# A change to a kernel

A Trainium2 kernel in Tile for eight cores. Each change is traced through the code before it is run; then its result is given, and at the end why.

## The reference

~~~python
import jax, jax.numpy as jnp
from jax import lax
import numpy as np
D_MODEL = 2048
BATCH = 1
SEQ = 512
DEPTH = 1
CONV_GROUPS = 8
CONV_WIDTH = D_MODEL // 2
CONV_K = 3
SGU_GROUPS = 8
SGU_WIDTH = D_MODEL // 2
SGU_GROUP_DIM = SGU_WIDTH // SGU_GROUPS
CHUNK = 128
N_BRANCH = 2
BRANCH_WIDTH = CONV_WIDTH
D_IN = 3 * CONV_WIDTH + 2 * SGU_WIDTH + N_BRANCH * D_MODEL
N_EXPERT_GROUPS = 4
EXPERTS_PER_GROUP = 8
N_EXPERTS = N_EXPERT_GROUPS * EXPERTS_PER_GROUP
TOP_K = 2
D_EXPERT = D_MODEL // 4
MOE_BLOCK = 128
EPS = 1e-6
kernel_name = "hybrid_conv_sgu_hmoe_block"
def rmsnorm(x, g):
    xf = x.astype(jnp.float32)
    y = xf * lax.rsqrt(jnp.mean(xf * xf, axis=-1, keepdims=True) + EPS)
    return (y * g.astype(jnp.float32)).astype(x.dtype)
def layernorm(x, g, b):
    xf = x.astype(jnp.float32)
    mu = jnp.mean(xf, axis=-1, keepdims=True)
    xc = xf - mu
    var = jnp.mean(xc * xc, axis=-1, keepdims=True)
    y = xc * lax.rsqrt(var + EPS)
    return (y * g.astype(jnp.float32) + b.astype(jnp.float32)).astype(x.dtype)
def hybrid_mixer(xn, w_in, b_gate, conv_w, ln_v_g, ln_v_b, sgu_w, sgu_b, w_branch, w_out):
    bsz, s, _ = xn.shape
    proj = xn @ w_in
    c_pre, b_post, xa, z, gates = jnp.split(
        proj, [CONV_WIDTH, 2 * CONV_WIDTH, 3 * CONV_WIDTH, 3 * CONV_WIDTH + 2 * SGU_WIDTH], axis=-1)
    xc = c_pre * xa
    xp = jnp.pad(xc, ((0, 0), (CONV_K - 1, 0), (0, 0)))
    conv = conv_w[0] * xp[:, 0:s]
    for k in range(1, CONV_K):
        conv = conv + conv_w[k] * xp[:, k:k + s]
    y_a = b_post * conv
    z = jax.nn.gelu(z)
    u, v = jnp.split(z, 2, axis=-1)
    v = layernorm(v, ln_v_g, ln_v_b)
    v = v.reshape(bsz, s // CHUNK, CHUNK, SGU_GROUPS, SGU_GROUP_DIM)
    causal = jnp.tril(jnp.ones((CHUNK, CHUNK), dtype=bool))
    ws = jnp.where(causal[None], sgu_w, jnp.zeros_like(sgu_w))
    mixed = jnp.einsum('gts,bnsgc->bntgc', ws, v) + sgu_b.T[:, :, None]
    y_b = u * mixed.reshape(bsz, s, SGU_WIDTH)
    branches = jnp.stack([y_a, y_b], axis=2)
    br = jnp.einsum('bsrw,rwd->bsrd', branches, w_branch)
    g = jax.nn.sigmoid(gates + b_gate).reshape(bsz, s, N_BRANCH, D_MODEL)
    merged = jnp.sum(g * br, axis=2)
    return merged @ w_out
def hier_moe(xn, router_g, router_g_b, router_e, router_e_b, w_gate, w_up, w_down):
    bsz, s, d = xn.shape
    n = bsz * s
    xt = xn.reshape(n, d)
    g_logits = (xt @ router_g + router_g_b).astype(jnp.float32)
    g_prob = jax.nn.softmax(g_logits, axis=-1)
    g_idx = jnp.argmax(g_logits, axis=-1)
    g_w = jnp.take_along_axis(g_prob, g_idx[:, None], axis=1)[:, 0]
    e_logits = (xt @ router_e + router_e_b).astype(jnp.float32).reshape(n, N_EXPERT_GROUPS, EXPERTS_PER_GROUP)
    e_sel = jnp.take_along_axis(e_logits, g_idx[:, None, None], axis=1)[:, 0]
    e_prob = jax.nn.softmax(e_sel, axis=-1)
    top_w, top_i = lax.top_k(e_prob, TOP_K)
    top_w = top_w / jnp.sum(top_w, axis=-1, keepdims=True)
    expert_id = (g_idx[:, None] * EXPERTS_PER_GROUP + top_i).astype(jnp.int32)
    weight = (g_w[:, None] * top_w).astype(xt.dtype)
    a = n * TOP_K
    flat_e = expert_id.reshape(a)
    flat_tok = jnp.repeat(jnp.arange(n, dtype=jnp.int32), TOP_K)
    flat_w = weight.reshape(a)
    order = jnp.argsort(flat_e)
    sorted_e = flat_e[order]
    counts = jnp.bincount(flat_e, length=N_EXPERTS).astype(jnp.int32)
    start = jnp.cumsum(counts) - counts
    padded = (counts + MOE_BLOCK - 1) // MOE_BLOCK * MOE_BLOCK
    pad_end = jnp.cumsum(padded)
    pad_start = pad_end - padded
    rank = jnp.arange(a, dtype=jnp.int32) - start[sorted_e]
    dest = pad_start[sorted_e] + rank
    p = -(-a // MOE_BLOCK) * MOE_BLOCK + N_EXPERTS * MOE_BLOCK
    buf_tok = jnp.zeros((p,), jnp.int32).at[dest].set(flat_tok[order])
    buf_w = jnp.zeros((p,), xt.dtype).at[dest].set(flat_w[order])
    n_blocks = p // MOE_BLOCK
    block_e = jnp.minimum(
        jnp.searchsorted(pad_end, jnp.arange(n_blocks, dtype=jnp.int32) * MOE_BLOCK, side='right'),
        N_EXPERTS - 1)
    xb = xt[buf_tok].reshape(n_blocks, MOE_BLOCK, d)
    def expert_block(args):
        xblk, e = args
        h = jax.nn.silu(xblk @ w_gate[e]) * (xblk @ w_up[e])
        return h @ w_down[e]
    yb = lax.map(expert_block, (xb, block_e))
    y = jax.ops.segment_sum(yb.reshape(p, d) * buf_w[:, None], buf_tok, num_segments=n)
    return y.reshape(bsz, s, d)
def setup_float32(seed: int = 0) -> dict:
    key = jax.random.key(0)
    ks = jax.random.split(key, 24)
    def nrm(k, shape, scale):
        return jax.random.normal(k, shape, jnp.float32) * scale
    d = D_MODEL
    return {
        "x": nrm(ks[0], (BATCH, SEQ, d), 1.0),
        "norm1_g": 1.0 + nrm(ks[1], (DEPTH, d), 0.02),
        "w_in": nrm(ks[2], (DEPTH, d, D_IN), d ** -0.5),
        "b_gate": nrm(ks[3], (DEPTH, N_BRANCH * d), 0.02),
        "conv_w": nrm(ks[4], (DEPTH, CONV_K, CONV_WIDTH), CONV_K ** -0.5),
        "ln_v_g": 1.0 + nrm(ks[5], (DEPTH, SGU_WIDTH), 0.02),
        "ln_v_b": nrm(ks[6], (DEPTH, SGU_WIDTH), 0.02),
        "sgu_w": nrm(ks[7], (DEPTH, SGU_GROUPS, CHUNK, CHUNK), CHUNK ** -0.5),
        "sgu_b": 1.0 + nrm(ks[8], (DEPTH, SGU_GROUPS, CHUNK), 0.02),
        "w_branch": nrm(ks[9], (DEPTH, N_BRANCH, BRANCH_WIDTH, d), BRANCH_WIDTH ** -0.5),
        "w_out": nrm(ks[10], (DEPTH, d, d), d ** -0.5),
        "norm2_g": 1.0 + nrm(ks[11], (DEPTH, d), 0.02),
        "router_g": nrm(ks[12], (DEPTH, d, N_EXPERT_GROUPS), d ** -0.5),
        "router_g_b": nrm(ks[13], (DEPTH, N_EXPERT_GROUPS), 0.01),
        "router_e": nrm(ks[14], (DEPTH, d, N_EXPERTS), d ** -0.5),
        "router_e_b": nrm(ks[15], (DEPTH, N_EXPERTS), 0.01),
        "w_gate": nrm(ks[16], (DEPTH, N_EXPERTS, d, D_EXPERT), d ** -0.5),
        "w_up": nrm(ks[17], (DEPTH, N_EXPERTS, d, D_EXPERT), d ** -0.5),
        "w_down": nrm(ks[18], (DEPTH, N_EXPERTS, D_EXPERT, d), D_EXPERT ** -0.5),
        "final_g": 1.0 + nrm(ks[19], (d,), 0.02),
    }
def reference_float32(x, norm1_g, w_in, b_gate, conv_w, ln_v_g, ln_v_b, sgu_w, sgu_b, w_branch, w_out,
              norm2_g, router_g, router_g_b, router_e, router_e_b, w_gate, w_up, w_down, final_g):
    h = x
    for l in range(DEPTH):
        h = h + hybrid_mixer(rmsnorm(h, norm1_g[l]), w_in[l], b_gate[l], conv_w[l], ln_v_g[l], ln_v_b[l],
                             sgu_w[l], sgu_b[l], w_branch[l], w_out[l])
        h = h + hier_moe(rmsnorm(h, norm2_g[l]), router_g[l], router_g_b[l], router_e[l], router_e_b[l],
                         w_gate[l], w_up[l], w_down[l])
    return rmsnorm(h, final_g)
_drawn_inputs = setup_float32
def setup_float32(seed=0):
    import zlib
    import numpy as np
    out = dict(_drawn_inputs(seed))
    spreads = {}
    factors = {'b_gate': 3.573,
     'ln_v_g': 18.981,
     'ln_v_b': 21.524,
     'sgu_b': 14.431,
     'router_g_b': 17.749,
     'router_e_b': 22.021,
     'final_g': 8.479,
     'norm2_g': 4.738}
    for name, (base, spread) in spreads.items():
        noise = np.random.default_rng([zlib.crc32(name.encode()), seed]).standard_normal(out[name].shape)
        drawn = base * np.exp(spread * noise) if base else spread * noise
        out[name] = __import__('jax').numpy.asarray(drawn.astype(out[name].dtype))
    for name, factor in factors.items():
        out[name] = (out[name] * factor).astype(out[name].dtype)
    return out
def setup_inputs():
    return {k: jnp.asarray(v).astype(jnp.bfloat16) for k, v in setup_float32(0).items()}
def reference(**inputs):
    out = reference_float32(**{k: v.astype(jnp.float32) for k, v in inputs.items()})
    return jax.tree.map(lambda v: v.astype(jnp.bfloat16), out)
~~~

## The kernel

This version passes the check below. Parts that the changes do not touch are left out, as marked.

~~~python
import concourse.bass as bass
from concourse import mybir
from concourse.masks import make_identity
F32 = mybir.dt.float32
BF = mybir.dt.bfloat16
F16 = mybir.dt.float16
I32 = mybir.dt.int32
U32 = mybir.dt.uint32
AF = mybir.ActivationFunctionType
OP = mybir.AluOpType
AX = mybir.AxisListType
G = [list(range(8))]
KB = 1024
EPS = 1e-6
SC = 2.0 ** -6
ALL = ("core_a", "core_b", "hbm")
def input_shard_spec():
    return {
# ... lines 19 to 21 left out
        "w_branch": (None, None, None, ALL),
        "w_out": (None, None, ALL),
        "sgu_w": (None, ALL, None, None),
        "sgu_b": (None, ALL, None),
        "ln_v_g": (None, ALL),
        "ln_v_b": (None, ALL),
        "conv_w": (None, None, ALL),
    }
def kernel(tc, ins, outs):
    nc = tc.nc
    pid = nc.partition_id()
    V, S, T, P = nc.vector, nc.scalar, nc.tensor, nc.gpsimd
    ybuf = nc.dram_tensor("ybuf", [4, 8, 4, 128, 256], BF)
    loads = []
    def load(out, in_, depth=3, eng=None, after=None):
        d = (eng or nc.sync).dma_start(out=out, in_=in_)
        if depth and len(loads) >= depth:
            tc.add_manual_dep(
                d.ins, loads[-depth].ins.name,
                mybir.DependencyInfo(mybir.DependencyClass.Sync, mybir.DependencyReason.DATA),
                reason="bound the loads in flight")
        if after is not None:
            tc.add_manual_dep(
                d.ins, after.ins.name,
                mybir.DependencyInfo(mybir.DependencyClass.Sync, mybir.DependencyReason.DATA),
                reason="leave the queues to the exchange")
        if depth:
            loads.append(d)
        return d
    win = ins["w_in"].rearrange("o (k p) n -> p (o k) n", p=128)
    with tc.sbuf_pool(name="big", bufs=1) as big, tc.sbuf_pool(name="cst", bufs=1) as cst, tc.psum_pool(name="psum", bufs=1) as pp:
        banks = [pp.tile([128, 512], F32, name="bank%d" % i) for i in range(8)]
        turn = {"ps": 0, "pst": 0}
        def ps():
            turn["ps"] += 1
            return banks[turn["ps"] % 6]
        def pst(dt):
            turn["pst"] += 1
            return banks[6 + turn["pst"] % 2][:, 0:256].bitcast(dt)
        def bt(name, shape, dt, off):
            return big.tile(shape, dt, name=name, offset=off)
        x_tok = bt("x_tok", [128, 4, 2048], BF, 0)
        y_all = bt("y_all", [128, 8, 2, 512], F16, 160 * KB)
        xnT = bt("xnT", [128, 16, 512], F16, 96 * KB)
        m_all = bt("m_all", [128, 8, 2, 512], F16, 112 * KB)
        def ct(name, shape, dt):
            return cst.tile(shape, dt, name=name)
        st_all = ct("st_all", [128, 8, 24], F32)
        lg_all = ct("lg_all", [128, 8, 148], F32)
        id32 = ct("id32", [128, 128], F32)
        id16 = ct("id16", [128, 128], F16)
        rows = ct("rows", [40, 128], BF)
        cols = ct("cols", [128, 40], F32)
        lng = ct("lng", [128, 128], BF)
        lnb = ct("lnb", [128, 128], BF)
        g2bc = ct("g2bc", [128, 256], BF)
        fgbc = ct("fgbc", [128, 256], BF)
        rbias = ct("rbias", [128, 36], BF)
        rt = ct("rt", [128, 2, 36], BF)
        xmine = ct("xmine", [128, 4, 256], BF)
        wst = ct("wst", [128, 128], BF)
        wsT = ct("wsT", [128, 128], BF)
        sgb = ct("sgb", [1, 128], BF)
        ones_r = ct("ones_r", [1, 128], F16)
        ones_b = ct("ones_b", [128, 128], BF)
        tri = ct("tri", [128, 128], BF)
        iota128 = ct("iota128", [128, 128], F32)
        iota32 = ct("iota32", [128, 32], F32)
        dsc = ct("dsc", [128, 4], F32)
        h = ct("h", [128, 4, 256], F32)
        prt = ct("prt", [128, 148], F32)
        make_identity(nc, id32[:])
        V.tensor_copy(out=id16[:], in_=id32[:])
        V.memset(ones_r[:], 1.0)
        V.memset(ones_b[:], 1.0)
        P.affine_select(out=tri[:], in_=ones_b[:], pattern=[[1, 128]], compare_op=OP.is_gt, fill=0.0, base=0, channel_multiplier=-1)
        P.iota(iota128[:], pattern=[[1, 128]], base=0, channel_multiplier=0, allow_small_or_imprecise_dtypes=True)
        P.iota(iota32[:], pattern=[[1, 32]], base=0, channel_multiplier=0, allow_small_or_imprecise_dtypes=True)
        P.iota(dsc[:], pattern=[[-1, 4]], base=4, channel_multiplier=0, allow_small_or_imprecise_dtypes=True)
        nhalf = ct("nhalf", [128, 4], F32)
        V.memset(nhalf[:], -0.5)
        dsc8 = ct("dsc8", [128, 8], F32)
# ... lines 104 to 128 stand in the diff
            load(w[:], win[:, :, bass.ds(pid * 256 + 5120 + 2048 * r, 256)])
            gw.append(w)
        w_br = bt("w_br", [128, 16, 256], BF, 80 * KB)
# ... lines 132 to 144 stand in the diff
                    return mx.tile(shape, dt, name=name, tag=name, bufs=bufs)
                with tc.collective(replica_groups=G, shared_outs=[st_all[:], y_all[:], m_all[:]], sems=5) as cc:
                    def small_cols(r0, r1):
                        pt = pst(BF)
                        T.transpose(pt[:, 0:r1 - r0], rows[r0:r1, :], idb[r0:r1, r0:r1])
                        V.tensor_copy(out=cols[:, r0:r1], in_=pt[:, 0:r1 - r0])
                    small_cols(0, 16)
                    junk = bt("junk", [128, 512], BF, 144 * KB)
# ... lines 153 to 195 stand in the diff
                        g = bt("g%d%d" % (d, r), [128, 512], F16, (88 + 2 * d + r) * KB)
                        tg = mt("tg", [128, 512], F32, 2)
# ... lines 198 to 257 stand in the diff
                            gate(d, r)
                        tmp = []
                        for r in range(2):
                            pbr = ps()
                            for k in range(8):
                                T.matmul(pbr[:], lhsT=w_br[:, r * 8 + k, d * 128:(d + 1) * 128], rhs=y_all[:, k, r, :], start=(k == 0), stop=(k == 7))
                            tt = bt("br%d" % r, [128, 512], F32, (138 + 2 * r) * KB)
                            V.tensor_tensor(out=tt[:], in0=pbr[:], in1=gs[d, r][:], op=OP.mult)
                            tmp.append(tt)
                        V.tensor_tensor(out=m[:, d, :], in0=tmp[0][:], in1=tmp[1][:], op=OP.add)
                        cc.remote_dma_broadcast_einops(m_all[:, :, d, :], m[:, d, :], remote_sem=cc.sems[3 + d], repeat="R p f -> S p R f")
# ... lines 269 to 279 stand in the diff
                        for t in range(4):
                            for r in range(8):
                                T.matmul(phs[t][:, 0:256], lhsT=m_all[:, r, d, t * 128:(t + 1) * 128], rhs=w_out[:, 2 * r + d, :], start=(d + r == 0), stop=(d + r == 8))
                    for t in range(4):
                        ph = phs[t]
                        V.tensor_tensor(out=h[:, t, :], in0=ph[:, 0:256], in1=xmine[:, t, :], op=OP.add)
                        V.tensor_tensor(out=hg[:, t, :], in0=h[:, t, :], in1=g2bc[:], op=OP.mult)
                        S.activation(out=jh[:], in_=h[:, t, :], func=AF.Square, accum_out=prt[:, 144 + t:145 + t])
                        pt = pst(F16)
                        for d in range(2):
                            T.transpose(pt[:, d * 128:(d + 1) * 128], hg[:, t, d * 128:(d + 1) * 128], id16[:])
                        S.copy(out=hgT[:, :, t * 128:(t + 1) * 128], in_=pt[:, 0:256].rearrange("p (d c) -> p d c", d=2))
                        V.tensor_copy(out=hb[:, t, :], in_=hg[:, t, :])
                        for d in range(2):
                            T.matmul(pl[:, t * 36:(t + 1) * 36], lhsT=hgT[:, d, t * 128:(t + 1) * 128], rhs=rt[:, d, :], start=(d == 0), stop=(d == 1))
                        if t == 3:
                            V.tensor_copy(out=prt[:, 0:144], in_=pl[:, 0:144])
                            cc.remote_dma_broadcast_einops(lg_all[:], prt[:], remote_sem=cc.sems[0], repeat="R p f -> S p R f")
                            cc.wait_inc(cc.sems[0], 16, acquire=[lg_all[:]])
# ... lines 299 to 304 stand in the diff
            a = bt("wg%d" % e, [128, 16, 512], BF, o)
            b = bt("wu%d" % e, [128, 16, 512], BF, o + 16 * KB)
            c = bt("wd%d" % e, [128, 4, 2048], BF, o + 32 * KB)
            for w, n in ((a, "w_gate"), (b, "w_up")):
                src = ins[n][0, e].rearrange("(k p) n -> p k n", p=128)
                for q in range(4):
                    load(w[:, q * 4:(q + 1) * 4, :], src[:, q * 4:(q + 1) * 4, :], after=last_send if (e > 1 or e == 1 and n == "w_up") else None)
            src = ins["w_down"][0, e].rearrange("(k p) n -> p k n", p=128)
            for q in range(4):
                load(c[:, q:q + 1, :], src[:, q:q + 1, :], after=last_send if e else None)
            wg.append(a), wu.append(b), wd.append(c)
        fin = bt("fin", [128, 8, 4, 129], F32, 48 * KB)
        with tc.collective(replica_groups=G, shared_outs=[ybuf[:], fin[:]], sems=8) as cc, \
                tc.sbuf_pool(name="moe", bufs=1) as mo:
            def mt(name, shape, dt, bufs=1):
                return mo.tile(shape, dt, name=name, tag=name, bufs=bufs)
            if True:
                lg = mt("lg", [128, 148], F32)
                lgr = lg_all[:].rearrange("p r f -> p f r")
                V.tensor_reduce(out=lg[:, 144:148], in_=lgr[:, 144:148, :], axis=AX.X, op=OP.add)
                rstd = mt("rstd", [128, 4], F32)
                V.tensor_scalar(rstd[:], lg[:, 144:148], 1.0 / 2048, EPS * SC * SC, op0=OP.mult, op1=OP.add)
                P.tensor_tensor(out=rstd[:], in0=rstd[:], in1=nhalf[:], op=OP.pow)
                V.tensor_reduce(out=lg[:, 0:144], in_=lgr[:, 0:144, :], axis=AX.X, op=OP.add)
                L = mt("L", [128, 4, 36], F32)
                V.tensor_tensor(out=L[:], in0=lg[:, 0:144].rearrange("p (t n) -> p t n", n=36), in1=rstd[:].unsqueeze(2).broadcast_to([128, 4, 36]), op=OP.mult)
                V.tensor_tensor(out=L[:], in0=L[:], in1=rbias[:].unsqueeze(1).broadcast_to([128, 4, 36]), op=OP.add)
                def first_max(src, n, dscore, name):
                    mxv = mt(name + "m", [128, 4], F32)
                    V.tensor_reduce(out=mxv[:], in_=src, axis=AX.X, op=OP.max)
                    oh = mt(name + "o", [128, 4, n], F32)
                    V.tensor_tensor(out=oh[:], in0=src, in1=mxv[:].unsqueeze(2).broadcast_to([128, 4, n]), op=OP.is_equal)
                    V.tensor_tensor(out=oh[:], in0=oh[:], in1=dscore.unsqueeze(1).broadcast_to([128, 4, n]), op=OP.mult)
                    m2 = mt(name + "n", [128, 4], F32)
                    V.tensor_reduce(out=m2[:], in_=oh[:], axis=AX.X, op=OP.max)
                    V.tensor_tensor(out=oh[:], in0=oh[:], in1=m2[:].unsqueeze(2).broadcast_to([128, 4, n]), op=OP.is_equal)
                    return mxv, oh
                gm, goh = first_max(L[:, :, 0:4], 4, dsc[:], "g")
                ex = mt("ex", [128, 4, 4], F32)
                V.tensor_tensor(out=ex[:], in0=L[:, :, 0:4], in1=gm[:].unsqueeze(2).broadcast_to([128, 4, 4]), op=OP.subtract)
                S.activation(out=ex[:], in_=ex[:], func=AF.Exp)
                gwt = mt("gwt", [128, 4], F32)
                V.tensor_reduce(out=gwt[:], in_=ex[:], axis=AX.X, op=OP.add)
                V.reciprocal(out=gwt[:], in_=gwt[:])
                el4 = mt("el4", [128, 4, 4, 8], F32)
                V.tensor_tensor(out=el4[:], in0=L[:, :, 4:36].rearrange("p t (g j) -> p t g j", j=8), in1=goh[:].unsqueeze(3).broadcast_to([128, 4, 4, 8]), op=OP.mult)
                es = mt("es", [128, 4, 8], F32)
                V.tensor_reduce(out=es[:], in_=el4[:].rearrange("p t g j -> p t j g"), axis=AX.X, op=OP.add)
                m1, o1 = first_max(es[:], 8, dsc8[:], "a")
                V.scalar_tensor_tensor(es[:], o1[:], -1e30, es[:], op0=OP.mult, op1=OP.add)
                m2, o2 = first_max(es[:], 8, dsc8[:], "b")
                w1 = mt("w1", [128, 4], F32)
                w2 = mt("w2", [128, 4], F32)
                V.tensor_tensor(out=w2[:], in0=m2[:], in1=m1[:], op=OP.subtract)
                S.activation(out=w2[:], in_=w2[:], func=AF.Exp)
                V.tensor_scalar(w1[:], w2[:], 1.0, None, op0=OP.add)
                V.reciprocal(out=w1[:], in_=w1[:])
                V.scalar_tensor_tensor(w1[:], w1[:], SC, gwt[:], op0=OP.mult, op1=OP.mult)
                V.tensor_tensor(out=w2[:], in0=w2[:], in1=w1[:], op=OP.mult)
                M1 = mt("M1", [128, 4, 4, 8], F32)
                M2 = mt("M2", [128, 4, 4, 8], F32)
                M = mt("M", [128, 4, 32], BF)
                for Mi, oi in ((M1, o1), (M2, o2)):
                    V.tensor_tensor(out=Mi[:], in0=goh[:].unsqueeze(3).broadcast_to([128, 4, 4, 8]), in1=oi[:].unsqueeze(2).broadcast_to([128, 4, 4, 8]), op=OP.mult)
                V.tensor_tensor(out=M[:], in0=M1[:].rearrange("p t g j -> p t (g j)"), in1=M2[:].rearrange("p t g j -> p t (g j)"), op=OP.add)
                pk = banks[7][:, 0:160].rearrange("p (t e) -> p t e", e=32)
                for t in range(5):
                    if t < 4:
                        T.matmul(pk[:, t, :], lhsT=tri[:], rhs=M[:, t, :], start=True, stop=(t == 0))
                    for u in range(t):
                        T.matmul(pk[:, t, :], lhsT=ones_b[:], rhs=M[:, u, :], start=(t == 4 and u == 0), stop=(u == t - 1))
                rk = mt("rk", [128, 5, 32], F32)
                V.tensor_copy(out=rk[:], in_=pk)
                cnt = mt("cnt", [1, 4], F32)
                cnti = mt("cnti", [1, 4], I32)
                V.tensor_scalar(cnt[:], rk[0:1, 4, bass.ds(pid * 4, 4)], 1.0, 128.0, op0=OP.max, op1=OP.min)
                V.tensor_copy(out=cnti[:], in_=cnt[:])
                r1 = mt("r1", [128, 4, 4], F32)
                V.tensor_scalar(r1[:], rk[:, 0:4, bass.ds(pid * 4, 4)], 1.0, None, op0=OP.add)
                V.tensor_tensor(out=r1[:], in0=r1[:], in1=M[:, :, bass.ds(pid * 4, 4)], op=OP.mult)
                V.tensor_scalar(r1[:], r1[:], -1.0, None, op0=OP.add)
                sel = mt("sel", [128, 4, 4, 128], BF)
                for e in range(4):
                    for t in range(4):
                        V.tensor_scalar(sel[:, e, t, :], iota128[:], r1[:, t, e:e + 1], rstd[:, t:t + 1], op0=OP.is_equal, op1=OP.mult)
                rowi = mt("rowi", [128, 4, 2], U32)
                for j, Mi in enumerate((M1, M2)):
# ... lines 392 to 396 left out
                    V.tensor_tensor(out=tm[:], in0=Mv, in1=rk[:, 0:4, :], op=OP.mult)
                    V.tensor_reduce(out=ro[:], in_=tm[:], axis=AX.X, op=OP.add)
                    V.tensor_scalar(hi[:], ro[:], 128.0, 3968.0, op0=OP.is_ge, op1=OP.mult)
                    for lim in (256.0, 384.0):
                        V.tensor_scalar(h2[:], ro[:], lim, 3968.0, op0=OP.is_ge, op1=OP.mult)
                        V.tensor_tensor(out=hi[:], in0=hi[:], in1=h2[:], op=OP.add)
                    V.tensor_tensor(out=ro[:], in0=ro[:], in1=hi[:], op=OP.add)
                    V.tensor_tensor(out=tm[:], in0=Mv, in1=iota32[:].unsqueeze(1).broadcast_to([128, 4, 32]), op=OP.mult)
                    V.tensor_reduce(out=hi[:], in_=tm[:], axis=AX.X, op=OP.add)
                    V.scalar_tensor_tensor(rowi[:, :, j], hi[:], 128.0, ro[:], op0=OP.mult, op1=OP.add)
            if True:
# ... lines 408 to 410 left out
                xsel = bt("xsel", [128, 4, 16, 128], BF, 144 * KB)
                srs = []
                for e in range(4):
                    rn = T.value_load(cnti[0:1, e:e + 1], min_val=1, max_val=128)
                    sr = T.shape_register(e)
                    T.move_shape([sr], [[(1, rn)]])
                    srs.append(sr)
                def select(e):
                    sr = srs[e]
                    for q in range(4):
                        for k4 in range(4):
                            k = q * 4 + k4
                            for t in range(4):
                                T.matmul(psel[q][:, k4, :].shape_from_register(sr), lhsT=hTok[:, k // 2, t, (k % 2) * 128:(k % 2 + 1) * 128],
                                         rhs=sel[:, e, t, :].shape_from_register(sr), start=(t == 0), stop=(t == 3))
                        (V.tensor_copy if q % 2 else S.copy)(out=xsel[:, e, q * 4:(q + 1) * 4, :], in_=psel[q])
                def expert(e):
                    sr = srs[e]
                    for w, p in ((wg, pgu[0]), (wu, pgu[1])):
                        for j in range(4):
                            for k in range(16):
                                T.matmul(p[:, j, :].shape_from_register(sr), lhsT=w[e][:, k, j * 128:(j + 1) * 128],
# ... lines 433 to 435 left out
                    S.activation(out=sg[:], in_=pgu[0], func=AF.Silu)
                    V.tensor_tensor(out=hT[:], in0=pgu[1], in1=sg[:], op=OP.mult)
                    ye = bt("ye%d" % e, [128, 4, 512], BF, (160 + 4 * (e % 2)) * KB)
                    for n in range(4):
                        p = pdn[n % 2]
                        for j in range(4):
                            T.matmul(p[:], lhsT=hT[:, j, :], rhs=wd[e][:, j, n * 512:(n + 1) * 512], start=(j == 0), stop=(j == 3))
                        (V.tensor_copy if n % 2 else S.copy)(out=ye[:, n, :], in_=p[:])
                    cc.remote_dma_broadcast_einops(ybuf[0, :, e], ye[:].rearrange("p a (b c) -> p (a b) c", c=256), remote_sem=cc.sems[e], rearrange="R p S c -> S R p c")
                    cc.wait_inc(cc.sems[e], 16, acquire=[ybuf[0, :, e]])
# ... lines 446 to 449 left out
                fout = bt("fout", [128, 4, 129], F32, 168 * KB)
# ... lines 451 to 453 left out
                o = bt("o", [128, 4, 8, 256], BF, 72 * KB)
                orr = outs[0].rearrange("o (t p) d -> p (o t) d", p=128)
                yrows = ybuf[:].rearrange("a b c p f -> (a b c p) f")
                gt = [[bt("gt%d%d" % (t, j), [128, 256], BF, 171 * KB + 512 * (2 * t + j)) for j in range(2)] for t in range(4)]
                for t in range(4):
                    for j, w in enumerate((w1, w2)):
                        P.indirect_dma_start(out=gt[t][j][:], out_offset=None, in_=yrows,
                                             in_offset=bass.IndirectOffsetOnAxis(ap=rowi[:, t, j:j + 1], axis=0))
                for t in range(4):
                    for j, w in enumerate((w1, w2)):
                        V.scalar_tensor_tensor(h[:, t, :], gt[t][j][:], w[:, t:t + 1], h[:, t, :], op0=OP.mult, op1=OP.add)
                    S.activation(out=jk[:], in_=h[:, t, :], func=AF.Square, accum_out=fout[:, t, 128:129])
                    V.tensor_tensor(out=fout[:, t, 0:128].bitcast(BF), in0=h[:, t, :], in1=fgbc[:], op=OP.mult)
                    cc.remote_dma_broadcast_einops(fin[:, :, t, :], fout[:, t, :], remote_sem=cc.sems[4 + t], repeat="R p f -> S p R f")
                    cc.wait_inc(cc.sems[4 + t], 16, acquire=[fin[:, :, t, :]])
                for t in range(4):
                    V.tensor_reduce(out=sq[:, t:t + 1], in_=fin[:, :, t, 128], axis=AX.X, op=OP.add)
                    V.tensor_scalar(sq[:, t:t + 1], sq[:, t:t + 1], 1.0 / 2048, EPS * SC * SC, op0=OP.mult, op1=OP.add)
                    S.activation(out=sq[:, t:t + 1], in_=sq[:, t:t + 1], func=AF.Sqrt)
                    V.reciprocal(out=rs[:, t:t + 1], in_=sq[:, t:t + 1])
                    V.tensor_scalar(o[:, t], fin[:, :, t, 0:128].bitcast(BF), rs[:, t:t + 1], None, op0=OP.mult)
                    nc.sync.dma_start(out=orr[:, t, :], in_=o[:, t].rearrange("p r c -> p (r c)"))
~~~

## The check

Each version is built for the chip and then run in the instruction-level simulator with its race detector on. The run must end, and the outputs must be finite and agree with the reference within bounds. A version can fail by a data race, a semaphore race, a deadlock, NaN or inf, wrong values, a read of memory that it has not written, or a refusal by the build. The simulator fills memory that was never written with NaN and refuses most reads of bytes that still belong to an earlier tile. Tile gives a tile its slot at its first write; tiles of one tag take their slots in the order in which the code first writes them, while other ready work may be reordered; a deadlock over slots is found when the kernel is built.

## Change 1, to the kernel above

~~~diff
--- before.py
+++ after.py
@@ -104,25 +104,29 @@
         P.iota(dsc8[:], pattern=[[-1, 8]], base=8, channel_multiplier=0, allow_small_or_imprecise_dtypes=True)
         idb = ct("idb", [128, 128], BF)
         V.tensor_copy(out=idb[:], in_=id32[:])
+        V.memset(rows[:], 0.0)
+        order = tc.manual_schedule(engines={mybir.EngineType.SP, mybir.EngineType.PE, mybir.EngineType.Activation, mybir.EngineType.DVE})
+        order.__enter__()
         xr = ins["x"].rearrange("o (t p) d -> p (o t) d", p=128)
-        A = nc.scalar
-        V.memset(rows[:], 0.0)
-        A.dma_start(out=rows[0:16, :], in_=ins["norm1_g"].rearrange("o (k p) -> (o k) p", p=128))
+        Y = nc.sync
+        nc.scalar.dma_start(out=rows[0:16, :], in_=ins["norm1_g"].rearrange("o (k p) -> (o k) p", p=128))
         offs = {"v": 4096, "u": 3072, "c": 0, "a": 2048, "b": 1024}
         wins = {n: bt("win_%s" % n, [128, 16, 128], BF, (16 + 4 * i) * KB) for i, n in enumerate("vucab")}
         for c in range(4):
             load(x_tok[:, :, c * 512:(c + 1) * 512], xr[:, :, c * 512:(c + 1) * 512], depth=0)
             load(wins["v"][:, c * 4:(c + 1) * 4, :], win[:, c * 4:(c + 1) * 4, bass.ds(pid * 128 + 4096, 128)], depth=0)
-        for n in "ucab":
+        for n in "uc":
             load(wins[n][:], win[:, :, bass.ds(pid * 128 + offs[n], 128)])
         for r in range(2):
-            A.dma_start(out=rows[32 + 2 * r:34 + 2 * r, :],
+            Y.dma_start(out=rows[32 + 2 * r:34 + 2 * r, :],
                         in_=ins["b_gate"][0:1, bass.ds(pid * 256 + 2048 * r, 256)].rearrange("o (k p) -> (o k) p", p=128))
-        A.dma_start(out=rows[36:39, :], in_=ins["conv_w"].rearrange("o k p -> (o k) p"))
-        P.dma_start(out=wst[:], in_=ins["sgu_w"].rearrange("o g t s -> t (o g s)"))
-        P.dma_start(out=sgb[:], in_=ins["sgu_b"].rearrange("o g t -> o (g t)"))
-        P.dma_start(out=lng[:], in_=ins["ln_v_g"].broadcast_to([128, 128]))
-        P.dma_start(out=lnb[:], in_=ins["ln_v_b"].broadcast_to([128, 128]))
+        Y.dma_start(out=rows[36:39, :], in_=ins["conv_w"].rearrange("o k p -> (o k) p"))
+        Y.dma_start(out=wst[:], in_=ins["sgu_w"].rearrange("o g t s -> t (o g s)"))
+        Y.dma_start(out=sgb[:], in_=ins["sgu_b"].rearrange("o g t -> o (g t)"))
+        for n in "ab":
+            load(wins[n][:], win[:, :, bass.ds(pid * 128 + offs[n], 128)])
+        Y.dma_start(out=lng[:], in_=ins["ln_v_g"].broadcast_to([128, 128]))
+        Y.dma_start(out=lnb[:], in_=ins["ln_v_b"].broadcast_to([128, 128]))
         gw = []
         for r in range(2):
             w = bt("wing%d" % r, [128, 16, 256], BF, (64 + 8 * r) * KB)
@@ -132,13 +136,13 @@
         load(w_br[:], ins["w_branch"].rearrange("o r (k p) n -> p (o r k) n", p=128))
         w_out = bt("w_out", [128, 16, 256], BF, 128 * KB)
         load(w_out[:], ins["w_out"].rearrange("o (k p) n -> p (o k) n", p=128))
-        P.dma_start(out=xmine[:], in_=xr[:, :, bass.ds(pid * 256, 256)])
-        P.dma_start(out=g2bc[:], in_=ins["norm2_g"][0:1, bass.ds(pid * 256, 256)].broadcast_to([128, 256]))
-        P.dma_start(out=fgbc[:], in_=ins["final_g"].rearrange("(o d) -> o d", o=1)[0:1, bass.ds(pid * 256, 256)].broadcast_to([128, 256]))
-        P.dma_start(out=rbias[:, 0:4], in_=ins["router_g_b"][0:1, :].broadcast_to([128, 4]))
-        P.dma_start(out=rbias[:, 4:36], in_=ins["router_e_b"][0:1, :].broadcast_to([128, 32]))
-        P.dma_start(out=rt[:, :, 0:4], in_=ins["router_g"][0, bass.ds(pid * 256, 256), :].rearrange("(k p) n -> p k n", p=128))
-        P.dma_start(out=rt[:, :, 4:36], in_=ins["router_e"][0, bass.ds(pid * 256, 256), :].rearrange("(k p) n -> p k n", p=128))
+        Y.dma_start(out=xmine[:], in_=xr[:, :, bass.ds(pid * 256, 256)])
+        Y.dma_start(out=g2bc[:], in_=ins["norm2_g"][0:1, bass.ds(pid * 256, 256)].broadcast_to([128, 256]))
+        Y.dma_start(out=rbias[:, 0:4], in_=ins["router_g_b"][0:1, :].broadcast_to([128, 4]))
+        Y.dma_start(out=rbias[:, 4:36], in_=ins["router_e_b"][0:1, :].broadcast_to([128, 32]))
+        Y.dma_start(out=rt[:, :, 0:4], in_=ins["router_g"][0, bass.ds(pid * 256, 256), :].rearrange("(k p) n -> p k n", p=128))
+        Y.dma_start(out=rt[:, :, 4:36], in_=ins["router_e"][0, bass.ds(pid * 256, 256), :].rearrange("(k p) n -> p k n", p=128))
+        Y.dma_start(out=fgbc[:], in_=ins["final_g"].rearrange("(o d) -> o d", o=1)[0:1, bass.ds(pid * 256, 256)].broadcast_to([128, 256]))
         if True:
             with tc.sbuf_pool(name="mix", bufs=1) as mx:
                 def mt(name, shape, dt, bufs=1):
@@ -153,43 +157,97 @@
                     ssc = mt("ssc", [128, 4, 4], F32)
                     ss = mt("ss", [128, 4], F32)
                     pv = ps()
-                    order = tc.manual_schedule(engines={mybir.EngineType.Activation})
-                    order.__enter__()
-                    for c in range(4):
-                        for k in range(4 * c, 4 * c + 4):
-                            p = pst(BF)
+                    def vmm(k):
+                        T.matmul(pv[:], lhsT=wins["v"][:, k, :], rhs=xnT[:, k, :], start=(k == 0), stop=(k == 15))
+                    for k in range(16):
+                        p = pst(BF)
+                        for t in range(4):
+                            T.transpose(p[:, t * 128:(t + 1) * 128], x_tok[:, t, k * 128:(k + 1) * 128], idb[:])
+                        V.tensor_scalar(xnT[:, k, :], p[:], cols[:, k:k + 1], None, op0=OP.mult)
+                        if k >= 2:
+                            vmm(k - 2)
+                        if k % 4 == 0:
+                            c = k // 4
                             for t in range(4):
-                                T.transpose(p[:, t * 128:(t + 1) * 128], x_tok[:, t, k * 128:(k + 1) * 128], idb[:])
-                            if k % 4 == 3:
-                                S.activation(out=xnT[:, k, :], in_=p[:], func=AF.Copy, scale=cols[:, k:k + 1])
-                            else:
-                                V.tensor_scalar(xnT[:, k, :], p[:], cols[:, k:k + 1], None, op0=OP.mult)
-                            T.matmul(pv[:], lhsT=wins["v"][:, k, :], rhs=xnT[:, k, :], start=(k == 0), stop=(k == 15))
-                        for t in range(4):
-                            S.activation(out=junk[:], in_=x_tok[:, t, c * 512:(c + 1) * 512], func=AF.Square, accum_out=ssc[:, t, c:c + 1])
-                    order.__exit__(None, None, None)
+                                S.activation(out=junk[:], in_=x_tok[:, t, c * 512:(c + 1) * 512], func=AF.Square, accum_out=ssc[:, t, c:c + 1])
+                    vmm(14)
+                    vmm(15)
+                    def proj(w, c0=0):
+                        p = ps()
+                        for k in range(16):
+                            T.matmul(p[:], lhsT=w[:, k, c0:c0 + 128], rhs=xnT[:, k, :], start=(k == 0), stop=(k == 15))
+                        return p
                     V.tensor_reduce(out=ss[:], in_=ssc[:], axis=AX.X, op=OP.add)
                     V.tensor_scalar(ss[:], ss[:], 1.0 / 2048, EPS, op0=OP.mult, op1=OP.add)
                     P.tensor_tensor(out=ss[:], in0=ss[:], in1=nhalf[:], op=OP.pow)
                     diag = bt("diag", [128, 4, 128], F16, 144 * KB)
                     for t in range(4):
                         V.tensor_scalar(diag[:, t, :], id32[:], ss[:, t:t + 1], None, op0=OP.mult)
+                    pu = proj(wins["u"])
                     prb = ps()
                     T.matmul(prb[:], lhsT=ones_b[:], rhs=diag[:].rearrange("p a b -> p (a b)"), start=True, stop=True)
                     rbc = mt("rbc", [128, 512], F32)
                     rbc2 = bt("rbc2", [128, 512], F32, 148 * KB)
                     V.tensor_copy(out=rbc[:], in_=prb[:])
+                    tv = mt("tg", [128, 512], F32, 2)
+                    gv = bt("gv", [128, 512], F16, 146 * KB)
+                    V.tensor_tensor(out=tv[:], in0=pv[:], in1=rbc[:], op=OP.mult)
+                    S.activation(out=gv[:], in_=tv[:], func=AF.Gelu_apprx_tanh)
+                    gu = mt("gu", [128, 512], F32)
+                    V.tensor_tensor(out=gu[:], in0=pu[:], in1=rbc[:], op=OP.mult)
+                    S.activation(out=gu[:], in_=gu[:], func=AF.Gelu_apprx_tanh)
                     V.tensor_tensor(out=rbc2[:], in0=rbc[:], in1=rbc[:], op=OP.mult)
+                    pc = proj(wins["c"])
+                    pvt = pst(F16)
+                    for t in range(4):
+                        T.transpose(pvt[:, t * 128:(t + 1) * 128], gv[:, t * 128:(t + 1) * 128], id16[:])
                     small_cols(32, 39)
                     pt = pst(BF)
                     T.transpose(pt[:, 0:128], wst[:], idb[:])
+                    vt = mt("vt", [128, 4, 128], F32)
+                    V.tensor_copy(out=vt[:].rearrange("p a b -> p (a b)"), in_=pvt)
+                    st = mt("st", [128, 4, 6], F32)
+                    for t in range(4):
+                        V.bn_stats(out=st[:, t, :], in_=vt[:, t, :])
+                    cc.remote_dma_broadcast_einops(st_all[:], st[:].rearrange("p a b -> p (a b)"), remote_sem=cc.sems[0], repeat="R p f -> S p R f")
+                    cc.wait_inc(cc.sems[0], 16, acquire=[st_all[:]])
+                    cpre = bt("cpre", [128, 512], F32, 152 * KB)
+                    V.tensor_tensor(out=cpre[:], in0=pc[:], in1=rbc2[:], op=OP.mult)
                     V.tensor_copy(out=wst[:], in_=pt[:, 0:128])
                     P.affine_select(out=wsT[:], in_=wst[:], pattern=[[1, 128]], compare_op=OP.is_ge, fill=0.0, base=0, channel_multiplier=-1)
-                    def proj(w, c0=0):
-                        p = ps()
-                        for k in range(16):
-                            T.matmul(p[:], lhsT=w[:, k, c0:c0 + 128], rhs=xnT[:, k, :], start=(k == 0), stop=(k == 15))
-                        return p
+                    y = mt("y", [128, 2, 512], F16)
+                    def send_y(r):
+                        cc.remote_dma_broadcast_einops(y_all[:, :, r, :], y[:, r, :], remote_sem=cc.sems[1 + r], repeat="R p f -> S p R f")
+                        cc.wait_inc(cc.sems[1 + r], 16, acquire=[y_all[:, :, r, :]])
+                    pxa = proj(wins["a"])
+                    xc = mt("xc", [128, 514], F32)
+                    V.memset(xc[:, 0:2], 0.0)
+                    V.tensor_tensor(out=xc[:, 2:514], in0=pxa[:], in1=cpre[:], op=OP.mult)
+                    cv = bt("cv", [128, 512], F32, 150 * KB)
+                    V.tensor_scalar(cv[:], xc[:, 0:512], cols[:, 36:37], None, op0=OP.mult)
+                    V.scalar_tensor_tensor(cv[:], xc[:, 1:513], cols[:, 37:38], cv[:], op0=OP.mult, op1=OP.add)
+                    V.scalar_tensor_tensor(cv[:], xc[:, 2:514], cols[:, 38:39], cv[:], op0=OP.mult, op1=OP.add)
+                    V.tensor_tensor(out=cv[:], in0=cv[:], in1=rbc[:], op=OP.mult)
+                    mv = mt("mv", [128, 4, 2], F32)
+                    vh = bt("vh", [128, 4, 128], F16, 154 * KB)
+                    sta = st_all[:].rearrange("p r (t s) -> p r t s", s=6)
+                    for t in range(4):
+                        V.bn_aggr(out=mv[:, t, :], in_=sta[:, :, t, :])
+                    V.tensor_scalar(mv[:, :, 1], mv[:, :, 1], EPS, None, op0=OP.add)
+                    P.tensor_tensor(out=mv[:, :, 1], in0=mv[:, :, 1], in1=nhalf[:], op=OP.pow)
+                    pb = proj(wins["b"])
+                    for t in range(4):
+                        V.tensor_scalar(vt[:, t, :], vt[:, t, :], mv[:, t, 0:1], mv[:, t, 1:2], op0=OP.subtract, op1=OP.mult)
+                    V.tensor_tensor(out=vt[:], in0=vt[:], in1=lng[:].unsqueeze(1).broadcast_to([128, 4, 128]), op=OP.mult)
+                    V.tensor_tensor(out=vh[:], in0=vt[:], in1=lnb[:].unsqueeze(1).broadcast_to([128, 4, 128]), op=OP.add)
+                    V.scalar_tensor_tensor(y[:, 0, :], pb[:], SC, cv[:], op0=OP.mult, op1=OP.mult)
+                    send_y(0)
+                    pm = ps()
+                    for t in range(4):
+                        T.matmul(pm[:, t * 128:(t + 1) * 128], lhsT=vh[:, t, :], rhs=wsT[:], start=True, stop=False)
+                        T.matmul(pm[:, t * 128:(t + 1) * 128], lhsT=ones_r[:], rhs=sgb[:], start=False, stop=True)
+                    V.scalar_tensor_tensor(y[:, 1, :], pm[:], SC, gu[:], op0=OP.mult, op1=OP.mult)
+                    send_y(1)
                     gs = {}
                     def gate(d, r):
                         pg = proj(gw[r], d * 128)
@@ -198,60 +256,6 @@
                         V.tensor_tensor(out=tg[:], in0=pg[:], in1=rbc[:], op=OP.mult)
                         S.activation(out=g[:], in_=tg[:], func=AF.Sigmoid, bias=cols[:, 32 + 2 * r + d:33 + 2 * r + d])
                         gs[d, r] = g
-                    tv = mt("tg", [128, 512], F32, 2)
-                    gv = bt("gv", [128, 512], F16, 146 * KB)
-                    V.tensor_tensor(out=tv[:], in0=pv[:], in1=rbc[:], op=OP.mult)
-                    S.activation(out=gv[:], in_=tv[:], func=AF.Gelu_apprx_tanh)
-                    pu = proj(wins["u"])
-                    gu = mt("gu", [128, 512], F32)
-                    V.tensor_tensor(out=gu[:], in0=pu[:], in1=rbc[:], op=OP.mult)
-                    S.activation(out=gu[:], in_=gu[:], func=AF.Gelu_apprx_tanh)
-                    pvt = pst(F16)
-                    for t in range(4):
-                        T.transpose(pvt[:, t * 128:(t + 1) * 128], gv[:, t * 128:(t + 1) * 128], id16[:])
-                    vt = mt("vt", [128, 4, 128], F32)
-                    V.tensor_copy(out=vt[:].rearrange("p a b -> p (a b)"), in_=pvt)
-                    st = mt("st", [128, 4, 6], F32)
-                    for t in range(4):
-                        V.bn_stats(out=st[:, t, :], in_=vt[:, t, :])
-                    cc.remote_dma_broadcast_einops(st_all[:], st[:].rearrange("p a b -> p (a b)"), remote_sem=cc.sems[0], repeat="R p f -> S p R f")
-                    cc.wait_inc(cc.sems[0], 16, acquire=[st_all[:]])
-                    y = mt("y", [128, 2, 512], F16)
-                    def send_y(r):
-                        cc.remote_dma_broadcast_einops(y_all[:, :, r, :], y[:, r, :], remote_sem=cc.sems[1 + r], repeat="R p f -> S p R f")
-                        cc.wait_inc(cc.sems[1 + r], 16, acquire=[y_all[:, :, r, :]])
-                    pc = proj(wins["c"])
-                    cpre = bt("cpre", [128, 512], F32, 152 * KB)
-                    V.tensor_tensor(out=cpre[:], in0=pc[:], in1=rbc2[:], op=OP.mult)
-                    pxa = proj(wins["a"])
-                    xc = mt("xc", [128, 514], F32)
-                    V.memset(xc[:, 0:2], 0.0)
-                    V.tensor_tensor(out=xc[:, 2:514], in0=pxa[:], in1=cpre[:], op=OP.mult)
-                    pb = proj(wins["b"])
-                    cv = bt("cv", [128, 512], F32, 150 * KB)
-                    V.tensor_scalar(cv[:], xc[:, 0:512], cols[:, 36:37], None, op0=OP.mult)
-                    V.scalar_tensor_tensor(cv[:], xc[:, 1:513], cols[:, 37:38], cv[:], op0=OP.mult, op1=OP.add)
-                    V.scalar_tensor_tensor(cv[:], xc[:, 2:514], cols[:, 38:39], cv[:], op0=OP.mult, op1=OP.add)
-                    V.tensor_tensor(out=cv[:], in0=cv[:], in1=rbc[:], op=OP.mult)
-                    mv = mt("mv", [128, 4, 2], F32)
-                    vh = bt("vh", [128, 4, 128], F16, 154 * KB)
-                    sta = st_all[:].rearrange("p r (t s) -> p r t s", s=6)
-                    for t in range(4):
-                        V.bn_aggr(out=mv[:, t, :], in_=sta[:, :, t, :])
-                    V.tensor_scalar(mv[:, :, 1], mv[:, :, 1], EPS, None, op0=OP.add)
-                    P.tensor_tensor(out=mv[:, :, 1], in0=mv[:, :, 1], in1=nhalf[:], op=OP.pow)
-                    for t in range(4):
-                        V.tensor_scalar(vt[:, t, :], vt[:, t, :], mv[:, t, 0:1], mv[:, t, 1:2], op0=OP.subtract, op1=OP.mult)
-                    V.tensor_tensor(out=vt[:], in0=vt[:], in1=lng[:].unsqueeze(1).broadcast_to([128, 4, 128]), op=OP.mult)
-                    V.tensor_tensor(out=vh[:], in0=vt[:], in1=lnb[:].unsqueeze(1).broadcast_to([128, 4, 128]), op=OP.add)
-                    V.scalar_tensor_tensor(y[:, 0, :], pb[:], SC, cv[:], op0=OP.mult, op1=OP.mult)
-                    send_y(0)
-                    pm = ps()
-                    for t in range(4):
-                        T.matmul(pm[:, t * 128:(t + 1) * 128], lhsT=vh[:, t, :], rhs=wsT[:], start=True, stop=False)
-                        T.matmul(pm[:, t * 128:(t + 1) * 128], lhsT=ones_r[:], rhs=sgb[:], start=False, stop=True)
-                    V.scalar_tensor_tensor(y[:, 1, :], pm[:], SC, gu[:], op0=OP.mult, op1=OP.mult)
-                    send_y(1)
                     m = bt("m", [128, 2, 512], F16, 136 * KB)
                     for d in range(2):
                         for r in range(2):
@@ -269,11 +273,11 @@
                         cc.wait_inc(cc.sems[3 + d], 16, acquire=[m_all[:, :, d, :]])
                 hTok = bt("hTok", [128, 8, 4, 256], BF, 160 * KB)
                 with tc.collective(replica_groups=G, shared_outs=[lg_all[:], hTok[:]], sems=5) as cc:
+                    V.tensor_scalar(xmine[:], xmine[:], SC, None, op0=OP.mult)
                     hg = bt("hg", [128, 4, 256], F16, 152 * KB)
                     hb = bt("hb", [128, 4, 256], BF, 154 * KB)
                     hgT = bt("hgT", [128, 2, 512], F16, 156 * KB)
                     jh = bt("jh", [128, 256], BF, 158 * KB)
-                    V.tensor_scalar(xmine[:], xmine[:], SC, None, op0=OP.mult)
                     pl = ps()
                     phs = [ps() for t in range(4)]
                     for d in range(2):
@@ -299,6 +303,7 @@
                         cc.remote_dma_broadcast_einops(hTok[:, :, t, :], hb[:, t, :], remote_sem=cc.sems[1 + t], repeat="R p f -> S p R f")
                         cc.wait_inc(cc.sems[1 + t], 16, acquire=[hTok[:, :, t, :]])
                     last_send = cc.last_trigger
+        order.__exit__(None, None, None)
         wg, wu, wd = [], [], []
         for e in range(4):
             o = 48 * KB * (e % 3)
~~~

### Trace

1. Hunks in order.
   - Hunk 1: the `rows` memset moves up. `tc.manual_schedule` over SP, PE, Activation and DVE opens before the loads. Small loads move from the `A` and `P` queues to `Y = nc.sync`, and the `uc` and `ab` loads are split.
   - Hunk 2: seven more small loads go to SP, with `fgbc` now last.
   - Hunk 3: the mixer body is reordered. The v matmul lags by two trips, all xnT scaling goes to DVE, and `proj` is defined earlier. The projections, gelu, statistics exchange, convolution and spatial gate are resequenced. Touched: `banks[0..5]` through `ps()`, banks 6 and 7 through `pst()`, tags `tg`, `gu`, `vt`, `st`, `xc`, `mv`, `y`, and sems 0 to 2.
   - Hunk 4: the moved code is removed from its old place.
   - Hunk 5: the `xmine` scaling moves up three lines.
   - Hunk 6: `order.__exit__` now follows the mixer.

2. Loads. Does any consumer lose its writer? `rows[0:16]` is loaded by `nc.scalar`, `rows[32:36]` by the `b_gate` pair and `rows[36:39]` by `conv_w`, all after `V.memset(rows[:], 0.0)` and all before `small_cols`. `wst`, `sgb`, `lng`, `lnb`, `xmine`, `g2bc`, `rbias`, `rt` and `fgbc` keep their destinations. None of these is a casting or accumulating DMA: the tiles are BF and the inputs are bfloat16. The Trainium skill's DMA page ties casts to the GpSimd queue, and here source and destination dtypes match, so SP is legal.

3. Loads in flight. `load` with depth 3 appends u, c, a, b, wing0, wing1, w_br, w_out. The fourth (b) waits on u, the fifth on c, and so on. Each wait names an earlier SP load, and nothing upstream of those loads needs a later SP instruction. The fixed SP order therefore makes no cycle.

4. Transpose loop. Trip k=0 takes `p`, four transposes, then the DVE write of `xnT[:, 0]`; no vmm yet. k=2 issues `vmm(0)` with start=True. k=15 issues `vmm(13)`, then `vmm(14)` and `vmm(15)`, the last with stop=True. All 16 are issued once and in order into `pv`, each after its xnT write. The squares run at k = 0, 4, 8, 12 with c = 0..3, filling every `ssc` column. `junk` at 144 KB has its last access at k=12, before `diag` first writes the same 144 KB. In forced order the slot is free by then.

5. `ps()` rotation, index turn % 6: `pv` turn 1 bank 1, `pu` 2 bank 2, `prb` 3 bank 3, `pc` 4 bank 4, `pxa` 5 bank 5, `pb` 6 bank 0, `pm` 7 bank 1. Is `pv` still wanted when `pm` writes bank 1? Its only reader, `V.tensor_tensor(out=tv[:], in0=pv[:], ...)`, stands far earlier. The gates then take turn 8 (bank 2) and 9 (bank 3), where `pu` and `prb` have been read. The branch matmuls take 10 (bank 4) and 11 (bank 5), after `cpre` and `xc`. Trip d=1 takes 12 to 15, banks 0 to 3. `pl` is 16, bank 4, and `phs` are 17 to 20, banks 5, 0, 1, 2. Each earlier tenant is read before its bank is taken again.

6. `pst()` rotation, bank 6 + turn % 2. `small_cols(0, 16)` is turn 1, bank 7. The loop takes turns 2 to 17: k=0 bank 6, k=1 bank 7, k=8 bank 6, k=15 bank 7, each read by `V.tensor_scalar` in the same trip. Then `pvt = pst(F16)` is turn 18, bank 6. `small_cols(32, 39)` is turn 19, bank 7. `pt = pst(BF)` is turn 20, bank 6 again. Does anything read `pvt` before the third call's transpose writes? The new order is:
   - `T.transpose(pvt[:, t * 128:...], gv[...], id16[:])` four times,
   - `small_cols(32, 39)`,
   - `T.transpose(pt[:, 0:128], wst[:], idb[:])`,
   - `V.tensor_copy(out=vt[:].rearrange(...), in_=pvt)`.

   The reader of `pvt` comes after the write through `pt`. Two calls apart means the same bank whatever the parity was.

7. Extent of the overlap. `pvt` is `banks[6][:, 0:256].bitcast(F16)`, 512 two-byte columns, bytes 0 to 1023 of the bank. `pt[:, 0:128]` as BF is bytes 0 to 255. That is exactly `pvt[:, 0:128]`, the t=0 chunk. The PSUM page of the Trainium skill says a 1- or 2-byte transpose overwrites and never accumulates, so those 256 bytes become the transposed `wst`. TensorE writes land in issue order by the same page, and manual scheduling of PE keeps the printed order.

8. Is it a race or an unwritten read? Both views belong to one tile, `bank6`, so Tile tracks PE then PE then DVE, and the copy waits for the last transpose. The bytes are written and belong to the same live tile. The old code took `pvt` after the `wst` copy had been read, so no earlier tenant was live there. Nothing here raises an error; the data is simply another matrix.

9. What is read? `vt[:, 0, :]` receives bf16 bits of `sgu_w` read as F16. A bf16 of about 0.09 has exponent 123, binary 01111011; the F16 exponent field is its top five bits, 01111, giving magnitudes between 1 and 2. An F16 inf or NaN would need a bf16 exponent of 248 or more, which weights of scale 128**-0.5 do not have. The values stay finite.

10. Propagation. `bn_stats` of `vt[:, 0]` goes to `st_all` on all eight cores. `vt` for tokens 0 to 127 is normalised, multiplied by `lng` (scaled near 19), cast to `vh` and matmuled with `wsT` into `pm[:, 0:128]`. So `y[:, 1]` for the first 128 tokens is wrong on every core. It flows through `w_br`, `w_out`, `h`, the router logits and the experts. A quarter of the tokens gets an unrelated spatial branch, far beyond rounding.

11. Remaining places. `wst` itself is right: its copy reads `pt` in bank 6, and the next `pst` user is in the second collective. `rbc2` is written before `cpre`. `cpre` at 152 KB and `vh` at 154 KB end before `hg` and `hb` first write. Tag `tg` has two slots for `tv` and four gate tiles; each is read by the activation directly after its write. DVE blocks at `bn_aggr` on sem 0, but `st` was written earlier in DVE order. The `xmine` scale needs only its load. The internals of the manual schedule are not printed; the printed order is itself a valid sequential order, so no cycle shows.

12. Weighing. One fault is found, and it holds on every schedule: the `pt` transpose replaces a quarter of `pvt` before `vt` copies it. It is ordered and finite, so the race and NaN checks should stay silent and the comparison with the reference should fail. The forecast is wrong values.

Verdict before the run: it gives wrong values (chance of passing: 3 in 100).

### Result

The version gave wrong values.

~~~text
AssertionError: relative error 6.104936e-01 > 2e-2
assert 0.6104936033738055 < 0.02
~~~

## Trying a fix

Steps 6 and 7 found it. The message's 6.104936e-01 against 2e-2 is the output error, from `pt` overwriting `pvt[:, 0:128]` in bank 6. The copy into `vt` must precede that transpose; moving it keeps the new sequence of projections and sends.

~~~diff
--- before.py
+++ after.py
@@ -202,9 +202,9 @@
                     for t in range(4):
                         T.transpose(pvt[:, t * 128:(t + 1) * 128], gv[:, t * 128:(t + 1) * 128], id16[:])
+                    vt = mt("vt", [128, 4, 128], F32)
+                    V.tensor_copy(out=vt[:].rearrange("p a b -> p (a b)"), in_=pvt)
                     small_cols(32, 39)
                     pt = pst(BF)
                     T.transpose(pt[:, 0:128], wst[:], idb[:])
-                    vt = mt("vt", [128, 4, 128], F32)
-                    V.tensor_copy(out=vt[:].rearrange("p a b -> p (a b)"), in_=pvt)
                     st = mt("st", [128, 4, 6], F32)
                     for t in range(4):
~~~

`vt` now reads all 512 columns of `pvt` before `pt` takes bank 6, and the transpose into `pt` waits for that read. The copy needs only the four `gv` transposes, which stand before it in the printed order, so no cycle arises. The bank turns and tile sizes do not change. What remains is a second fault hidden by the wrong values; the recount of `ps()` turns and of the offsets from 144 to 155 KB shows none. Chance of passing: 92 in 100.

The patched version passed the check.

The pass bears out the order that the patch restores; the patched version was not run on a chip. It cures the fault, because `vt` reads `pvt` before bank 6 is reused. `small_cols(32, 39)` uses bank 7 and did not need to move. Taking it and `pt` before `pvt` would also mend it, with `pt` then in bank 7.

## Why change 1 failed

The deciding rule is in the code: a tile from `pst()` must be read before the second later call's tile is written. In the earlier passing kernel `pvt` came after `pt`, and no `pst()` write fell between its transposes and its copy. A chip would be harmed as well: the PSUM page of the Trainium skill says that TensorE writes land in issue order and that such a transpose overwrites whatever its flag.

The trace in hindsight. The forecast of wrong values was right. Step 6 decided it, by numbering the `pst()` calls and placing the only reader of `pvt` after the write through `pt`; steps 7 and 9 hold as well. One detail in step 1 needs correcting: hunk 5 moves the `xmine` scaling up four lines (above `hg`, `hb`, `hgT` and `jh`), not three; nothing later rests on it. Step 11 admits a gap, "The internals of the manual schedule are not printed"; the run of change 1 ended and its outputs were compared with the reference, so there was no deadlock in the version tested. Which values were off is not printed, so the spread described in step 10 is likely rather than shown.

To carry over. When a change reorders code that draws PSUM tiles from a two-bank rotating helper, number the calls and check that each tile's last read stands before the write through the second later call.
